# A change to a kernel

A Trainium2 kernel in Tile. Each change is traced through the code before it is run; then its result is given, and at the end why.

## The inputs

From the reference program:

~~~python
D_MODEL = 1024
BATCH = 1
SEQ = 256
DEPTH = 2
HEAD_DIM = 64
ATTN_HEADS = 8
ATTN_WIDTH = ATTN_HEADS * HEAD_DIM
GLA_HEADS = 4
GLA_DK = 64
GLA_DV = 128
GLA_K_WIDTH = GLA_HEADS * GLA_DK
GLA_V_WIDTH = GLA_HEADS * GLA_DV
GLA_GATE_RANK = 16
GLA_TAU = 16.0
GLA_CHUNK = 64
MIX_WIDTH = ATTN_WIDTH + GLA_V_WIDTH
IN_WIDTH = 3 * ATTN_WIDTH + 2 * GLA_K_WIDTH + 2 * GLA_V_WIDTH + GLA_GATE_RANK
D_FF = -(-8 * D_MODEL // (3 * 256)) * 256
ROPE_THETA = 500000.0
ROPE_DIM = HEAD_DIM // 4
DILATED_PATTERNS = ((128, 1), (512, 4), (2048, 16))
N_PATTERNS = len(DILATED_PATTERNS)
N_KEYS = DILATED_PATTERNS[0][0] // DILATED_PATTERNS[0][1] + 1
Q_BLOCK = 128
RMS_EPS = 1e-6
kernel_name = "hymba_dilated_gla_hybrid"
F32 = jnp.float32
_drawn_inputs = setup_inputs
def setup_inputs(seed: int = 0) -> dict:
    key = jax.random.key(seed)
    ks = jax.random.split(key, 16)
    L, D = DEPTH, D_MODEL
    def nrm(k, shape, fan_in):
        return jax.random.normal(k, shape, F32) * (fan_in ** -0.5)
    def gain(k, shape):
        return 1.0 + 0.05 * jax.random.normal(k, shape, F32)
    return {
        "x": jax.random.normal(ks[0], (BATCH, SEQ, D), F32),
        "mix_pre_norm": gain(ks[1], (L, D)),
        "mix_post_norm": gain(ks[2], (L, D)),
        "ffn_pre_norm": gain(ks[3], (L, D)),
        "ffn_post_norm": gain(ks[4], (L, D)),
        "w_in": nrm(ks[5], (L, D, IN_WIDTH), D),
        "gla_w_gate_up": nrm(ks[6], (L, GLA_GATE_RANK, GLA_K_WIDTH), GLA_GATE_RANK),
        "gla_b_gate": 0.1 * jax.random.normal(ks[7], (L, GLA_K_WIDTH), F32),
        "gla_out_norm": gain(ks[8], (L, GLA_V_WIDTH)),
        "attn_out_norm": gain(ks[9], (L, ATTN_WIDTH)),
        "w_out": nrm(ks[10], (L, MIX_WIDTH, D), MIX_WIDTH),
        "w_gate": nrm(ks[11], (L, D, D_FF), D),
        "w_up": nrm(ks[12], (L, D, D_FF), D),
        "w_down": nrm(ks[13], (L, D_FF, D), D_FF),
    }
def setup_inputs(seed=0):
    import zlib
    import numpy as np
    out = dict(_drawn_inputs(seed))
    spreads = {}
    factors = {}
    for name, (base, spread) in spreads.items():
        noise = np.random.default_rng([zlib.crc32(name.encode()), seed]).standard_normal(out[name].shape)
        drawn = base * np.exp(spread * noise) if base else spread * noise
        out[name] = __import__('jax').numpy.asarray(drawn.astype(out[name].dtype))
    for name, factor in factors.items():
        out[name] = (out[name] * factor).astype(out[name].dtype)
    return out
~~~

## The kernel

This version passes the check below. Parts that the changes do not touch are left out, as marked.

~~~python
import heapq
from contextlib import ExitStack
import numpy as np
import concourse.bacc as bacc
import concourse.bass as bass
import concourse.tile as tile
from concourse import mybir
from concourse._compat import with_exitstack
from concourse.bass_utils import run_bass_kernel_spmd
from concourse.masks import make_identity
F32 = mybir.dt.float32
R32 = mybir.dt.float32r
I32 = mybir.dt.int32
BF16 = mybir.dt.bfloat16
AF = mybir.ActivationFunctionType
ALU = mybir.AluOpType
PSUM = bass.MemoryType.PSUM
P = 128
S = 256
D = 1024
L = 2
H = 8
HD = 64
AW = 512
GH = 4
GDK = 64
GDV = 128
RANK = 16
CH = 64
IN_W = 3088
DFF = 2816
ROPE = 16
TAU = 16.0
EPS = 1e-6
NEG = -1e30
LEVELS = (16, 8, 4, 2, 1)
FF_CHUNKS = (512, 512, 512, 512, 384, 384)
NW = 9
NRAW = 4
NWARM = 4
UNITS0 = [(n, j) for n in ("aq", "ak", "gr", "gv", "av") for j in range(2)]
UNITS1 = [("gqk", 0), ("aq", 0), ("gqk", 1), ("aq", 1)] + UNITS0[2:]
BANKS = {"mm": 2, "tp": 2, "ac": 4}
SEM = 0.2
class Engine:
    def __init__(self, clock, name, eng):
        self.clock, self.name, self.eng = clock, name, eng
    def __getattr__(self, op):
        f = getattr(self.eng, op)
        def call(*args, **kw):
            aps = [a for a in args if isinstance(a, bass.AP)]
            ins = aps[1:] + [kw[k] for k in ("bias", "scale") if isinstance(kw.get(k), bass.AP)]
            outs = aps[:1]
            if isinstance(kw.get("accum_out"), bass.AP):
                outs.append(kw["accum_out"])
            elif op == "tensor_tensor_reduce":
                outs.append(ins.pop())
            if op == "matmul" and not kw.get("start"):
                ins.append(aps[0])
            self.clock.note(self.name, self.cost(op, aps, kw), ins, outs)
            return f(*args, **kw)
        return call
    def cost(self, op, aps, kw):
        n = 1
        for d in aps[0].shape[1:] if aps else ():
            n *= d
        if op in ("matmul", "transpose"):
# ... lines 68 to 70 left out
            if aps[1].dtype == R32:
                return max(n / 2400.0 + 0.003, cols / 1200.0)
            return 0.034 if n <= 32 else 2 * max(n / 1200.0, 0.4 * cols / 1200.0)
        if op == "dma_start":
            return n * 4 * aps[0].shape[0] / 360e3
# ... lines 76 to 83 left out
        if self.name == "Pool":
            return 0.55 if op == "tensor_tensor" else 0.1 + n / 960.0
        extra = 0.062 if op == "scalar_tensor_tensor" and len(aps) > 3 else 0.0
        return 0.068 + n / 960.0 + extra
class Clock:
    def __init__(self, nc):
        self.at = dict.fromkeys(("PE", "Act", "DVE", "Pool", "DMA"), 0.0)
        self.idle = 0.0
        self.queue = 0.5
# ... lines 93 to 96 left out
        self.slots = {}
# ... lines 98 to 100 left out
        self.count = 0
        self.pe = Engine(self, "PE", nc.tensor)
        self.act = Engine(self, "Act", nc.scalar)
        self.dve = Engine(self, "DVE", nc.vector)
        self.pool = Engine(self, "Pool", nc.gpsimd)
        self.dma = Engine(self, "DMA", nc.sync)
    @staticmethod
    def span(ap):
        pitch = ap.ap[0][0] or 1
        lo = ap.offset % pitch if pitch > 1 else ap.offset
        hi = lo + 1 + sum(abs(st) * (n - 1) for st, n in ap.ap[1:])
        return ap.tensor.name, lo, hi
    def ready(self, *aps):
        t = 0.0
        for ap in aps:
            name, lo, hi = self.span(ap)
            for l, h, e in self.writes.get(name, ()):
                if l < hi and lo < h:
                    t = max(t, e)
        return t
    def note(self, eng, cost, ins, outs):
        start = self.at[eng] if eng != "DMA" else 0.0
        for ap in outs:
            start = max(start, self.free.get(ap.tensor.name, 0.0))
        for ap in ins:
            r = self.ready(ap)
            start = max(start, r if eng == "PE" and ap in outs else r + SEM)
        if eng == "DMA":
            self.queue = max(self.queue, start, self.now()) + 0.47
# ... lines 130 to 137 left out
        self.at[eng] = end
        for b in banks:
            self.port[b] = (eng, end)
        for ap in ins + outs:
            self.last[ap.tensor.name] = end
        for ap in outs:
            name, lo, hi = self.span(ap)
            w = self.writes.setdefault(name, [])
            w[:] = [x for x in w if not (lo <= x[0] and x[1] <= hi)]
            w.append((lo, hi, end + (1.0 if eng == "DMA" else 0.0)))
    def tile(self, pool, shape, dtype, tag, bufs, name):
        slots = self.slots.setdefault(tag, [])
        free = 0.0
        while len(slots) >= bufs:
            done = [t for t in slots if t not in self.open]
            if done:
                t = min(done, key=lambda t: self.last.get(t, 0.0))
                slots.remove(t)
                free = self.last.get(t, 0.0) + SEM
                yield free
            else:
                yield self.now() + 0.1
        t = pool.tile(shape, dtype, tag=tag, bufs=bufs, name=name)
        slots.append(t.tensor.name)
        self.free[t.tensor.name] = free
        self.open.add(t.tensor.name)
        return t
    def close(self, *tiles):
        for t in tiles:
            self.open.discard(t.tensor.name)
    def after(self, new, old):
        self.free[new.tensor.name] = self.last.get(old.tensor.name, 0.0) + SEM
    def now(self):
        return max(self.at["PE"], self.idle)
    def spawn(self, gen, wake=0.0):
        self.count += 1
        heapq.heappush(self.tasks, (wake, self.count, gen))
    def settle(self):
        while True:
            for p in self.pumps:
                p()
            if not self.tasks or self.tasks[0][0] > self.now():
                return
            _, _, gen = heapq.heappop(self.tasks)
            wake = next(gen, None)
            if wake is not None:
                self.spawn(gen, wake)
    def run(self, main):
        for wake in main:
            while True:
                self.settle()
                if wake <= self.now():
                    break
                self.idle = min([wake, self.now() + 0.2] + [t[0] for t in self.tasks[:1]])
                self.idle = max(self.idle, self.now())
        while self.tasks:
            self.idle = max(self.now(), self.tasks[0][0])
            self.settle()
@with_exitstack
def trunk(ctx: ExitStack, tc: tile.TileContext, io: dict):
    nc = tc.nc
    const = ctx.enter_context(tc.tile_pool(name="const", bufs=1))
    wpool = ctx.enter_context(tc.tile_pool(name="wpool", bufs=NW))
    sb = ctx.enter_context(tc.tile_pool(name="sb", bufs=2))
    ps = ctx.enter_context(tc.tile_pool(name="ps", bufs=2, space=PSUM))
    ctx.enter_context(tc.manual_schedule())
    ck = Clock(nc)
    pe, act, dve, pool, dma, close = ck.pe, ck.act, ck.dve, ck.pool, ck.dma, ck.close
    def at(*aps):
        return ck.ready(*aps) + SEM
    def soon(*aps):
        return ck.ready(*aps) - 0.3
    def bank(tag, name):
        t = yield from ck.tile(ps, [P, 512], F32, tag, BANKS[tag], name)
        ck.port[t.tensor.name] = ("", 0.0)
        return t
    def t2(name):
        return ck.tile(sb, [P, 512], F32, "t2", 5, name)
    def wide(name):
        return ck.tile(sb, [P, D], F32, "wide", 2, name)
    def small(name, n=1):
        return sb.tile([P, n], F32, tag="small", bufs=20, name=name)
    queue = []
    def add(key, srcs, rows, n, g=None):
        step = max(1, 1056 // n)
        for k0 in range(0, rows, step):
            queue.append((key, k0, min(step, rows - k0), n, srcs, g))
    for l in range(L):
        w_in, w_out = io["w_in"][l], io["w_out"][l]
        add((l, "gqk"), [w_in[:, 1536:2048], w_in[:, 3072:3088]], 8, 528, 2 * l)
        for name, c0 in (("aq", 0), ("ak", 512), ("gr", 2560), ("gv", 2048), ("av", 1024)):
            add((l, name), [w_in[:, c0:c0 + 512]], 8, 512, 2 * l)
        add((l, "wo_g"), [w_out[512:1024, :]], 4, 1024)
        add((l, "wo_a"), [w_out[0:512, :]], 4, 1024)
        f0 = 0
        for c, fw in enumerate(FF_CHUNKS):
            add((l, "gate", c), [io["w_gate"][l][:, f0:f0 + fw]], 8, fw, 2 * l + 1)
            add((l, "up", c), [io["w_up"][l][:, f0:f0 + fw]], 8, fw, 2 * l + 1)
            if c:
                add((l, "down", c - 1), [io["w_down"][l][f0 - FF_CHUNKS[c - 1]:f0, :]],
                    FF_CHUNKS[c - 1] // P, 1024)
            f0 += fw
        last = len(FF_CHUNKS) - 1
        add((l, "down", last), [io["w_down"][l][f0 - FF_CHUNKS[last]:f0, :]],
            FF_CHUNKS[last] // P, 1024)
    where = {}
    for i, q in enumerate(queue):
        where.setdefault(q[0], []).append(i)
    raws, parts = [], []
    uses = [0] * len(queue)
    freed = [False] * len(queue)
    lows = [0]
    def load_next():
        key, k0, kk, n, srcs, g = queue[len(raws)]
        raw = wpool.tile([P, kk, n], F32, tag="raw", bufs=NRAW, name="raw")
        if len(raws) >= NRAW:
            ck.after(raw, raws[-NRAW])
        step = 1 if not raws else kk
        for k in range(0, kk, step):
            c0 = 0
            for src in srcs:
                w = src.shape[1]
                r0 = (k0 + k) * P
                dma.dma_start(raw[:, k:k + step, c0:c0 + w],
                              src[r0:r0 + step * P, :].rearrange("(k p) n -> p k n", p=P))
                c0 += w
        raws.append(raw)
    def split_next():
        key, k0, kk, n, srcs, g = queue[len(parts)]
        raw = raws[len(parts)]
        hi = wpool.tile([P, kk, n], R32, tag="wh", name="wh")
        lo = wpool.tile([P, kk, n], R32, tag="wl", name="wl")
        if len(parts) >= NW:
            for new, old in zip((hi, lo), parts[-NW]):
                ck.after(new, old)
        parts.append((hi, lo))
        ranges = [slice(0, kk)] if g is None else [slice(k, k + 1) for k in range(kk)]
        def run():
            for i, r in enumerate(ranges):
                gk = None if g is None else gcol[:, g * 8 + k0 + i:g * 8 + k0 + i + 1]
                yield ck.ready(raw[:, r, :]) - 0.1
                act.activation(hi[:, r, :], raw[:, r, :], AF.Copy, scale=1.0 if g is None else gk)
                yield soon(hi[:, r, :])
                if g is None:
                    dve.tensor_tensor(lo, raw, hi.bitcast(F32), op=ALU.subtract)
                else:
                    dve.scalar_tensor_tensor(lo[:, r, :], raw[:, r, :], gk,
                                             hi[:, r, :].bitcast(F32),
                                             op0=ALU.mult, op1=ALU.subtract)
            lows[0] += 1
        ck.spawn(run(), ck.now())
    def pump():
        while len(raws) < len(queue) and len(raws) < lows[0] + NRAW:
            load_next()
        i = len(parts)
        if (i < len(raws) and (i < NW or freed[i - NW]) and ck.ready(raws[i]) <= ck.now() + 0.2
                and ck.at["Act"] <= ck.now() + 0.5):
            split_next()
    def project(key, xt, outs, first=True, last=True, col_outer=False, only=None):
        idx = where[key]
        steps = []
        for i in idx:
            _, k0, kk, n, _, _ = queue[i]
            for k in range(kk):
                for o in range(len(outs)):
                    steps.append((o if col_outer else 0, i, k0, k, o))
        if col_outer:
            steps.sort()
        nk = sum(queue[i][2] for i in idx)
        cols, c = [], 0
        for o in outs:
            cols.append(slice(c, c + o.shape[-1]))
            c += o.shape[-1]
        if only is not None:
            steps = [t for t in steps if t[1] == idx[only]]
        left = {i: queue[i][2] * len(outs) for i in idx}
        for _, i, k0, k, o in steps:
            while lows[0] <= i:
                yield ck.now() + 0.2
            hi, lo = parts[i]
            xh, xl = xt[k0 + k]
            w_h, w_l = hi[:, k, cols[o]], lo[:, k, cols[o]]
            yield at(w_h, w_l, xh, xl)
            f = first and k0 + k == 0
            e = last and k0 + k == nk - 1
            pe.matmul(outs[o], xh, w_h, start=f, stop=False)
            pe.matmul(outs[o], xh, w_l, start=False, stop=False)
            pe.matmul(outs[o], xl, w_h, start=False, stop=e)
            left[i] -= 1
            if left[i] == 0:
                uses[i] += 1
                freed[i] = uses[i] == 2
    def gain(src, n, tag, bufs):
        t = sb.tile([P, n], F32, tag=tag, bufs=bufs, name=tag)
        dma.dma_start(t, bass.AP(tensor=src.tensor, offset=src.offset, ap=[[0, P], [1, n]]))
        return t
    gains = []
    for l in range(L):
        gains += [io["mix_post_norm"][l], io["ffn_post_norm"][l]]
    gtiles = {}
    def load_gain(i):
        if i < len(gains):
            gtiles[i] = gain(gains[i], D, "gain", 1)
    def rstd_of(parts_, n):
        v = small("var", n)
        if len(parts_) == 1:
            dve.tensor_scalar(v, parts_[0], EPS, None, op0=ALU.add)
        else:
            dve.scalar_tensor_tensor(v, parts_[0], EPS, parts_[1], op0=ALU.add, op1=ALU.add)
        r = small("rstd", n)
        pool.tensor_tensor(r, v, nhalf[:, :n], op=ALU.pow)
        return r
    def transpose_pe(src, t0, m, tp):
        for i in range(m):
            pe.transpose(tp[:, i * P:(i + 1) * P], src[:, (t0 + i) * P:(t0 + i + 1) * P], ident)
        return tp.rearrange("p (k t) -> p k t", t=P)[:, :m, :]
    def transpose_split(src, t0, m, j, name):
        hi = yield from ck.tile(sb, [P, 4, P], R32, f"xt{j}", 6, f"xh_{name}")
        lo = yield from ck.tile(sb, [P, 4, P], R32, f"xt{j}", 6, f"xl_{name}")
        tp = yield from bank("tp", f"tp_{name}")
        yield at(src[:, t0 * P:(t0 + m) * P])
        tv = transpose_pe(src, t0, m, tp)
        yield soon(tp)
        act.activation(hi[:, :m, :], tv, AF.Copy)
        dve.tensor_tensor(lo[:, :m, :], tv, hi[:, :m, :].bitcast(F32), op=ALU.subtract)
        close(tp)
        return [(hi[:, i, :], lo[:, i, :]) for i in range(m)]
    def close_x(xt):
        for hi, lo in xt:
            close(hi, lo)
    def pre_norm(j, out):
        xt = []
        for i in range(2):
            part = yield from transpose_split(h[j], 4 * i, 4, j, "x")
            xt += part
        out[j] = xt
        junk = yield from ck.tile(sb, [P, D], BF16, "t2", 5, "sq")
        yield soon(h[j])
        ms = small("ms")
        act.activation(junk, h[j], AF.Square, scale=1.0 / 32.0, accum_out=ms)
        close(junk)
        yield soon(ms)
        out[2][j] = rstd_of([ms], 1)
    def post_norm(j, banks, gi, then):
        g = gtiles[gi]
        ms, ts = [], []
        for i in range(2):
            t = yield from t2("pn")
            junk = yield from t2("sq")
            yield soon(banks[i])
            m = small("msh")
            act.activation(junk, banks[i], AF.Square, scale=1.0 / 32.0, accum_out=m)
            dve.tensor_tensor(t, banks[i], g[:, i * 512:(i + 1) * 512], op=ALU.mult)
            close(junk, banks[i])
            ms.append(m)
            ts.append(t)
        yield soon(*ms)
        r = rstd_of(ms, 1)
        yield soon(r)
        for i in range(2):
            c = slice(i * 512, (i + 1) * 512)
            dve.scalar_tensor_tensor(h[j][:, c], ts[i], r, h[j][:, c], op0=ALU.mult, op1=ALU.add)
            close(ts[i])
            if then is None:
                dma.dma_start(io["out"][0, j * P:(j + 1) * P, c], h[j][:, c])
        if j == 1:
            load_gain(gi + 1)
        if then is not None:
            yield from then
    def mixer(l, xin, xout):
        gi = 2 * l
        st = [dict() for _ in range(2)]
        mixed = [[None] * 8 for _ in range(2)]
        gup = sb.tile([RANK + 1, 256], F32, tag="gup", bufs=1, name="gup")
        g_attn = g_gla = None
        def row_gains():
            nonlocal g_gla
            dma.dma_start(gup[0:RANK, :], io["gla_w_gate_up"][l])
            dma.dma_start(gup[RANK:RANK + 1, :], io["gla_b_gate"][l:l + 1, :])
            g_gla = gain(io["gla_out_norm"][l], AW, "ghead", 1)
        def attn_gain():
            nonlocal g_attn
            g_attn = gain(io["attn_out_norm"][l], AW, "ghead", 1)
        def copy_out(src, j, t):
            while j not in xin[2]:
                yield ck.now() + 0.1
            yield soon(src, xin[2][j])
            act.activation(t, src, AF.Copy, scale=xin[2][j])
        def rows(hd):
            return slice((hd % 2) * GDK, (hd % 2 + 1) * GDK)
        def col(hd, t0):
            return (hd // 2) * P + t0
        def gla(j, qk):
            s = st[j]
            qks = yield from ck.tile(sb, [P, 529], F32, "qks", 1, "qks")
            pool.memset(qks[:, 528:529], 1.0)
            for i in range(2):
                yield from copy_out(qk[i][:, :264], j, qks[:, i * 264:(i + 1) * 264])
                close(qk[i])
            ltp = yield from bank("tp", "ltp")
            tp = yield from bank("tp", "tp_gqk")
            kq = yield from ck.tile(sb, [P, 512], F32, "kq", 2, "kq")
            yield at(qks)
            pe.transpose(ltp[0:RANK + 1, 0:P], qks[:, 512:529], ident)
            for i, c in enumerate((2, 3, 0, 1)):
                pe.transpose(tp[:, i * P:(i + 1) * P], qks[:, c * P:(c + 1) * P], ident)
            close(qks)
            lowt = sb.tile([RANK + 1, P], F32, tag="lowt", bufs=2, name="lowt")
            dve.tensor_copy(lowt, ltp[0:RANK + 1, 0:P])
            dve.tensor_copy(kq[:, 0:256], tp[:, 0:256])
            act.activation(kq[:, 256:512], tp[:, 256:512], AF.Copy, scale=GDK ** -0.5)
            close(ltp, tp)
            zb = yield from bank("tp", "z")
            yield at(lowt)
            for p in range(2):
                pe.matmul(zb[:, p * P:(p + 1) * P], gup[:, p * P:(p + 1) * P], lowt,
                          start=True, stop=True)
            z = zb[:, 0:256]
            e = sb.tile([P, 256], F32, tag="lsig", bufs=1, name="lsig")
# ... lines 457 to 463 left out
            b = yield from ck.tile(sb, [P, 256], F32, "decay", 1, "decay")
            dve.tensor_tensor_scan(b, scanm, e, 0.0, op0=ALU.mult, op1=ALU.add)
            b3 = b.rearrange("p (a t) -> p a t", t=P)
            exs = [None, None]
# ... lines 468 to 470 left out
            def ex(i):
                return exs[i // 4][:, i % 4, :]
            order = (32,) + LEVELS
            for i, ll in enumerate(order):
# ... lines 475 to 480 left out
                dve.tensor_tensor(ev[:, :, 1, :], bv[:, :, 1, :], ref, op=ALU.subtract)
                yield ck.at["DVE"] - 0.3
            yield soon(exs[0])
            act.activation(exs[0], exs[0], AF.Exp, scale=1.0 / TAU)
# ... lines 485 to 491 left out
            if j == 0:
                dve.tensor_tensor(xa[:, :, 0:CH], e64[:, :, 0:CH],
                                  bl1.to_broadcast([P, 2, CH]), op=ALU.add)
                dve.tensor_tensor(xa[:, :, CH:P], bl1.to_broadcast([P, 2, CH]),
                                  b3[:, :, CH:P], op=ALU.subtract)
            else:
                dve.tensor_copy(xa[:, :, 0:CH], b3[:, :, 0:CH])
                dve.tensor_tensor(xa[:, :, CH:P], b3[:, :, CH:P],
                                  bl0.to_broadcast([P, 2, CH]), op=ALU.add)
            close(b)
            yield soon(exs[1])
# ... lines 503 to 511 left out
            cross = sb.tile([P, 256], F32, tag=f"cross{j}", bufs=1, name=f"cross{j}")
# ... lines 513 to 556 left out
            dg = sb.tile([P, 2, 2, 32], F32, tag="dg", bufs=1, name="dg")
            pool.memset(dg, 0.0)
            if j == 1:
                s["pab"] = sb.tile([P, GH, P], F32, tag="pab", bufs=1, name="pab")
# ... lines 561 to 586 left out
        def gla_out(j, gv):
            s = st[j]
            t = sb.tile([P, 512], F32, tag="gv", bufs=2, name="gv")
# ... lines 590 to 612 left out
            dve.tensor_tensor(on, ob, s["gate"], op=ALU.mult)
# ... lines 614 to 622 left out
        def gate_of(j, gr):
            x = yield from t2("grs")
            e = sb.tile([P, 512], F32, tag="gate", bufs=2, name="gate")
# ... lines 626 to 641 left out
        kt = sb.tile([P, 4, 2 * P], F32, tag="kt", bufs=1, name="kt")
        def roped_t(j, src, dst):
# ... lines 644 to 650 left out
            a = sb.tile([P, H, ROPE], F32, tag="ra", bufs=1, name="ra")
            c = sb.tile([P, H, ROPE], F32, tag="rc", bufs=1, name="rc")
# ... lines 653 to 664 left out
        def attn_q(j, src):
            qt = sb.tile([P, 4, P], F32, tag="qt", bufs=2, name="qt")
            yield from roped_t(j, src, qt)
            st[j]["qt"] = qt
        def attn_k(j, src):
# ... lines 670 to 682 left out
            def one_group(gi, heads):
                sc = yield from bank("ac", "score")
                yield at(s["qt"], kt)
                for i, hd in enumerate(heads):
                    r = slice((hd % 2) * HD, (hd % 2 + 1) * HD)
                    pe.matmul(sc[:, i * nk:(i + 1) * nk], s["qt"][r, hd // 2, :],
                              kt[r, hd // 2, 0:nk], start=True, stop=True)
                pr = yield from ck.tile(sb, [P, 512], F32, "prob", 2, "prob")
                yield soon(sc)
                for i, hd in enumerate(heads):
                    c = slice(i * nk, (i + 1) * nk)
                    one = slice(hd, hd + 1)
                    dve.tensor_tensor_reduce(pr[:, c], sc[:, c], lc, -HD ** -0.5, -4.0 * NEG,
                                             ALU.add, ALU.min, nm[:, one])
                close(sc)
                for i, hd in enumerate(heads):
# ... lines 699 to 701 left out
                    act.activation(pr[:, c], pr[:, c], AF.Exp, bias=nm[:, one], scale=-1.0,
                                   accum_out=rs[:, one])
                tp = yield from bank("tp", "tp_prob")
                yield at(pr)
                for i in range(4):
                    pe.transpose(tp[:, i * P:(i + 1) * P], pr[:, i * P:(i + 1) * P], ident)
                close(pr)
                pt = yield from ck.tile(sb, [P, 512], F32, "ptile", 6, "ptile")
                yield soon(tp)
                if gi % 2:
                    dve.tensor_copy(pt, tp)
                else:
                    act.activation(pt, tp, AF.Copy)
                close(tp)
                for i, hd in enumerate(heads):
                    s["pts"][hd] = (pt, i * (j + 1))
            for gi, heads in enumerate(groups):
                ck.spawn(one_group(gi, heads), ck.now())
        def attn_v(j, src):
            s = st[j]
            t = sb.tile([P, 512], F32, tag="av", bufs=2, name="av")
            yield from copy_out(src, j, t)
            close(src)
            s["av"] = t
            ob = yield from bank("ac", "att_o")
            nb = j + 1
            for hd in range(H):
                while hd not in s["pts"]:
                    yield ck.now() + 0.1
                pt, i = s["pts"][hd]
                yield at(pt, t)
                c = slice(hd * HD, (hd + 1) * HD)
                for m in range(nb):
                    pe.matmul(ob[:, c], pt[:, (i + m) * P:(i + m + 1) * P],
                              st[m]["av"][:, c], start=(m == 0), stop=(m == nb - 1))
            close(*[pt for pt, _ in s["pts"].values()])
            ri = small("rinv", H)
# ... lines 739 to 753 left out
            yield soon(r)
            dve.tensor_scalar(on, on, r, None, op0=ALU.mult)
            mixed[j][0:4] = yield from transpose_split(on, 0, 4, j, "a")
            close(on)
        task = {"gqk": gla, "aq": attn_q, "ak": attn_k, "gr": gate_of, "gv": gla_out, "av": attn_v}
        def go(gen):
            ck.spawn(gen, ck.now())
        def pair_bank():
            a = yield from bank("mm", "gqk0")
            b = yield from bank("ac", "gqk1")
            return [a, b]
        def first_pair():
            outs = {}
            for part in range(4):
                for j in range(2):
                    while xin[j] is None:
                        yield ck.now() + 0.2
                    if j not in outs:
                        outs[j] = yield from pair_bank()
                    yield from project((l, "gqk"), xin[j], [o[:, :264] for o in outs[j]],
                                       only=part)
            for j in range(2):
                go(gla(j, outs[j]))
        def unit(name, j):
            while xin[j] is None:
                yield ck.now() + 0.2
            if name == "gqk":
                outs = yield from pair_bank()
                yield from project((l, name), xin[j], [o[:, :264] for o in outs])
                go(gla(j, outs))
            else:
                pb = yield from bank("mm", name)
                yield from project((l, name), xin[j], [pb])
                if name == "av":
                    close_x(xin[j])
                go(task[name](j, pb))
        if l:
            act.preload_act_table_set("natural_log_exp_and_others")
        row_gains()
        if l == 0:
            yield from first_pair()
        for name, j in UNITS1 if l else UNITS0:
            yield from unit(name, j)
        for j in range(2):
            bk = []
            for i in range(2):
                o = yield from bank("ac", f"wo{i}")
                bk.append(o)
            for part, lo in (("wo_g", 4), ("wo_a", 0)):
                while mixed[j][lo] is None:
                    yield ck.now() + 0.2
                yield from project((l, part), mixed[j][lo:lo + 4], bk, first=(lo == 4),
                                   last=(lo == 0))
                close_x(mixed[j][lo:lo + 4])
            go(post_norm(j, bk, gi, pre_norm(j, xout)))
    def ffn(l, xin, xout):
        gi = 2 * l + 1
        nch = len(FF_CHUNKS)
        acc = [None, None]
        hid = {}
        sgs = {}
        loaded = []
        def gate(c, j):
            while xin[j] is None:
                yield ck.now() + 0.2
            fw = FF_CHUNKS[c]
            gb = yield from bank("mm", "gate_ps")
            yield from project((l, "gate", c), xin[j], [gb[:, :fw]])
            ck.spawn(silu(c, j, gb), ck.now())
        def silu(c, j, gb):
            fw = FF_CHUNKS[c]
            sg = yield from t2("sg")
            while j not in xin[2]:
                yield ck.now() + 0.1
            yield soon(gb, xin[2][j])
            if not loaded:
                act.preload_act_table(AF.Silu)
                loaded.append(1)
            act.activation(sg[:, :fw], gb[:, :fw], AF.Silu, scale=xin[2][j])
            close(gb)
            sgs[c, j] = sg
        def up(c, j):
            fw = FF_CHUNKS[c]
            ub = yield from bank("mm", "up_ps")
            yield from project((l, "up", c), xin[j], [ub[:, :fw]])
            if c == nch - 1:
                close_x(xin[j])
            ck.spawn(hidden(c, j, ub), ck.now())
        def hidden(c, j, ub):
            m = FF_CHUNKS[c] // P
            while (c, j) not in sgs:
                yield ck.now() + 0.1
            sg = sgs[c, j]
            yield soon(ub, sg)
            dve.scalar_tensor_tensor(sg[:, :m * P], ub[:, :m * P], xin[2][j], sg[:, :m * P],
                                     op0=ALU.mult, op1=ALU.mult)
            close(ub)
            hid[c, j] = yield from transpose_split(sg, 0, m, j, "h")
            close(sg)
        def down(c, j):
            if acc[j] is None:
                acc[j] = []
                for i in range(2):
                    o = yield from bank("ac", f"dn{j}{i}")
                    acc[j].append(o)
            while (c, j) not in hid:
                yield ck.now() + 0.2
            yield from project((l, "down", c), hid[c, j], acc[j], first=(c == 0),
                               last=(c == nch - 1), col_outer=(c == nch - 1))
            close_x(hid[c, j])
        for c in range(nch):
            if c == 0:
                seq = [(gate, 0), (up, 0), (gate, 1), (up, 1)]
            else:
                seq = [(gate, 0), (gate, 1), (up, 0), (up, 1)]
            for part, j in seq:
                yield from part(c, j)
            if 0 < c < nch - 1:
                for j in range(2):
                    yield from down(c - 1, j)
        for j in range(2):
            yield from down(nch - 2, j)
            yield from down(nch - 1, j)
            then = pre_norm(j, xout) if l + 1 < L else None
            ck.spawn(post_norm(j, acc[j], gi, then), ck.now())
    act.preload_act_table_set("natural_log_exp_and_others")
    warm = sb.tile([P, P], F32, tag="kt", bufs=1, name="warm")
    dve.memset(warm, 0.0)
    nhalf = const.tile([P, 4], F32, name="nhalf")
    ident = const.tile([P, P], F32, name="ident")
    make_identity(nc, ident)
    pool.memset(nhalf, -0.5)
    gla_pt = []
    for j in range(2):
        t = const.tile([P, GH, P], F32, name=f"gla_pt{j}")
        pool.memset(t, 0.0)
        gla_pt.append(t)
    logc = const.tile([P, 3, P], F32, name="logc")
    rope = const.tile([P, 2, 2, ROPE], F32, name="rope")
    scanm = const.tile([P, 2 * P], F32, name="scanm")
    gmask = const.tile([P, len(LEVELS) + 1, 32], I32, name="gmask")
    h = [const.tile([P, D], F32, name=f"h{j}") for j in range(2)]
    grow = sb.tile([32, P], F32, tag="kq", bufs=2, name="grow")
    gcol = const.tile([P, 32], F32, name="gcol")
    for n in range(4):
        src = io[("mix_pre_norm", "ffn_pre_norm")[n % 2]][n // 2]
        dma.dma_start(grow[8 * n:8 * n + 8, :], src.rearrange("(k p) -> k p", p=P))
    for i in range(2):
        c = slice(i * 512, (i + 1) * 512)
        dma.dma_start(h[0][:, c], io["x"][0, 0:P, c])
        if i == 0:
            load_next()
    dma.dma_start(h[1], io["x"][0, P:2 * P, :])
    for _ in range(3):
        load_next()
    def start():
        wps = yield from bank("ac", "warm")
        for _ in range(NWARM):
            pe.matmul(wps[:, :P], warm, warm, start=True, stop=True)
        tp = yield from bank("tp", "tp_gain")
        yield at(grow)
        pe.transpose(tp[:, 0:32], grow, ident[0:32, 0:32])
        act.activation(gcol, tp[:, 0:32], AF.Copy)
        close(tp)
        ck.pumps.append(pump)
        for j in range(2):
            ck.spawn(pre_norm(j, xt), ck.now())
        yield at(h[0][:, 0:512]) + 1.0
        for _ in range(NWARM):
            pe.matmul(wps[:, :P], warm, warm, start=True, stop=True)
        close(wps)
        yield 20.0
        for t, name in ((rope, "rope"), (scanm, "scanm"), (logc, "logc"), (gmask, "gmask")):
            dma.dma_start(t, io[name])
        yield 60.0
        load_gain(0)
    xt = [None, None, {}]
    ck.spawn(start())
    def main():
        x = xt
        for l in range(L):
            xf = [None, None, {}]
            yield from mixer(l, x, xf)
            x = [None, None, {}]
            yield from ffn(l, xf, x)
    ck.run(main())
def tables():
    t = np.arange(S)
    dist = t[:, None] - t[None, :]
    mult = ((dist >= 0) & (dist <= 128)).astype(np.float64)
    mult += (dist >= 0) & (dist % 4 == 0) & (dist <= 512)
    mult += (dist >= 0) & (dist % 16 == 0) & (dist <= 2048)
    lc = np.where(mult > 0, 8.0 * np.log(np.maximum(mult, 1.0)), NEG).astype(np.float32)
    logc = np.stack([lc[:P, :P], lc[P:, :P], lc[P:, P:]], axis=1)
    half = ROPE // 2
    inv = np.float32(500000.0) ** (-(np.arange(half, dtype=np.float32) * np.float32(2.0))
                                   / np.float32(ROPE))
    ang = t.astype(np.float32)[:, None] * inv.astype(np.float32)[None, :]
    cos, sin = np.cos(ang), np.sin(ang)
    rope = np.stack([np.concatenate([cos, cos], 1), np.concatenate([-sin, sin], 1)], axis=1)
    rope = rope.reshape(2, P, 2, ROPE).transpose(1, 0, 2, 3).astype(np.float32)
    scanm = np.ones((P, 2 * P), np.float32)
    scanm[:, ::CH] = 0.0
    s = np.arange(32)[:, None]
    u = np.arange(32)[None, :]
    ms = [(s // (2 * ll) == u // (2 * ll)) & (s % (2 * ll) < ll) & (u % (2 * ll) >= ll)
          for ll in LEVELS] + [s == u]
    gmask = np.tile(np.stack(ms, axis=1), (4, 1, 1)).astype(np.int32)
    return {"logc": logc, "rope": rope, "scanm": scanm, "gmask": gmask}
def kernel(**inputs):
    arrays = {k: np.ascontiguousarray(np.asarray(v)) for k, v in inputs.items()}
    arrays.update({k: np.ascontiguousarray(v) for k, v in tables().items()})
    nc = bacc.Bacc("TRN2", target_bir_lowering=False, num_devices=1)
    io = {}
    for k, v in arrays.items():
        io[k] = nc.dram_tensor(k, v.shape, mybir.dt.from_np(v.dtype), kind="ExternalInput").ap()
    io["out"] = nc.dram_tensor("out_0_dram", arrays["x"].shape, F32, kind="ExternalOutput").ap()
    with tile.TileContext(nc) as tc:
        trunk(tc, io)
    if not nc.is_finalized():
        nc.finalize()
    r = run_bass_kernel_spmd(nc, [arrays], core_ids=[0])
    return r.results[0]["out_0_dram"]
~~~

## The check

Each version is built for the chip and then run in the instruction-level simulator with its race detector on. The run must end, and the outputs must be finite and agree with the reference within bounds. A version can fail by a data race, a semaphore race, a deadlock, NaN or inf, wrong values, a read of memory that it has not written, or a refusal by the build. The simulator fills memory that was never written with NaN and refuses most reads of bytes that still belong to an earlier tile. Tile gives a tile its slot at its first write; tiles of one tag take their slots in the order in which the code first writes them, while other ready work may be reordered; a deadlock over slots is found when the kernel is built.

## Change 1, to the kernel above

~~~diff
--- before.py
+++ after.py
@@ -37,8 +37,9 @@
 FF_CHUNKS = (512, 512, 512, 512, 384, 384)
 NW = 9
 NRAW = 4
-NWARM = 4
-UNITS0 = [(n, j) for n in ("aq", "ak", "gr", "gv", "av") for j in range(2)]
+NWARM = (6, 2)
+NSTEP = 3
+UNITS0 = [(n, j) for n in ("gqk", "ak", "gr", "gv", "av") for j in range(2)]
 UNITS1 = [("gqk", 0), ("aq", 0), ("gqk", 1), ("aq", 1)] + UNITS0[2:]
 BANKS = {"mm": 2, "tp": 2, "ac": 4}
 SEM = 0.2
@@ -224,15 +225,18 @@
             queue.append((key, k0, min(step, rows - k0), n, srcs, g))
     for l in range(L):
         w_in, w_out = io["w_in"][l], io["w_out"][l]
-        add((l, "gqk"), [w_in[:, 1536:2048], w_in[:, 3072:3088]], 8, 528, 2 * l)
-        for name, c0 in (("aq", 0), ("ak", 512), ("gr", 2560), ("gv", 2048), ("av", 1024)):
-            add((l, name), [w_in[:, c0:c0 + 512]], 8, 512, 2 * l)
+        for name in ("gqk", "aq", "ak", "gr", "gv", "av") if l else ("aq", "gqk", "ak", "gr", "gv", "av"):
+            if name == "gqk":
+                add((l, name), [w_in[:, 1536:2048], w_in[:, 3072:3088]], 8, 528, l)
+            else:
+                c0 = {"aq": 0, "ak": 512, "gr": 2560, "gv": 2048, "av": 1024}[name]
+                add((l, name), [w_in[:, c0:c0 + 512]], 8, 512, l)
         add((l, "wo_g"), [w_out[512:1024, :]], 4, 1024)
         add((l, "wo_a"), [w_out[0:512, :]], 4, 1024)
         f0 = 0
         for c, fw in enumerate(FF_CHUNKS):
-            add((l, "gate", c), [io["w_gate"][l][:, f0:f0 + fw]], 8, fw, 2 * l + 1)
-            add((l, "up", c), [io["w_up"][l][:, f0:f0 + fw]], 8, fw, 2 * l + 1)
+            add((l, "gate", c), [io["w_gate"][l][:, f0:f0 + fw]], 8, fw, L + l)
+            add((l, "up", c), [io["w_up"][l][:, f0:f0 + fw]], 8, fw, L + l)
             if c:
                 add((l, "down", c - 1), [io["w_down"][l][f0 - FF_CHUNKS[c - 1]:f0, :]],
                     FF_CHUNKS[c - 1] // P, 1024)
@@ -252,7 +256,7 @@
         raw = wpool.tile([P, kk, n], F32, tag="raw", bufs=NRAW, name="raw")
         if len(raws) >= NRAW:
             ck.after(raw, raws[-NRAW])
-        step = 1 if not raws else kk
+        step = 1 if len(raws) < NSTEP else kk
         for k in range(0, kk, step):
             c0 = 0
             for src in srcs:
@@ -315,6 +319,8 @@
             while lows[0] <= i:
                 yield ck.now() + 0.2
             hi, lo = parts[i]
+            while xt[k0 + k] is None:
+                yield ck.now() + 0.1
             xh, xl = xt[k0 + k]
             w_h, w_l = hi[:, k, cols[o]], lo[:, k, cols[o]]
             yield at(w_h, w_l, xh, xl)
@@ -354,8 +360,8 @@
     def transpose_split(src, t0, m, j, name):
         hi = yield from ck.tile(sb, [P, 4, P], R32, f"xt{j}", 6, f"xh_{name}")
         lo = yield from ck.tile(sb, [P, 4, P], R32, f"xt{j}", 6, f"xl_{name}")
+        yield at(src[:, t0 * P:(t0 + m) * P])
         tp = yield from bank("tp", f"tp_{name}")
-        yield at(src[:, t0 * P:(t0 + m) * P])
         tv = transpose_pe(src, t0, m, tp)
         yield soon(tp)
         act.activation(hi[:, :m, :], tv, AF.Copy)
@@ -371,6 +377,15 @@
             part = yield from transpose_split(h[j], 4 * i, 4, j, "x")
             xt += part
         out[j] = xt
+        yield from row_factor(j, out)
+    def first_x(j, out):
+        out[j] = [None] * 8
+        for i in range(2):
+            part = yield from transpose_split(h[j], 4 * i, 4, j, "x")
+            out[j][4 * i:4 * i + 4] = part
+        yield 11.0
+        yield from row_factor(j, out)
+    def row_factor(j, out):
         junk = yield from ck.tile(sb, [P, D], BF16, "t2", 5, "sq")
         yield soon(h[j])
         ms = small("ms")
@@ -410,8 +425,9 @@
         mixed = [[None] * 8 for _ in range(2)]
         gup = sb.tile([RANK + 1, 256], F32, tag="gup", bufs=1, name="gup")
         g_attn = g_gla = None
-        def row_gains():
+        def row_gains(wake):
             nonlocal g_gla
+            yield wake
             dma.dma_start(gup[0:RANK, :], io["gla_w_gate_up"][l])
             dma.dma_start(gup[RANK:RANK + 1, :], io["gla_b_gate"][l:l + 1, :])
             g_gla = gain(io["gla_out_norm"][l], AW, "ghead", 1)
@@ -769,11 +785,10 @@
                     while xin[j] is None:
                         yield ck.now() + 0.2
                     if j not in outs:
-                        outs[j] = yield from pair_bank()
-                    yield from project((l, "gqk"), xin[j], [o[:, :264] for o in outs[j]],
-                                       only=part)
+                        outs[j] = yield from bank("mm", "aq")
+                    yield from project((l, "aq"), xin[j], [outs[j]], only=part)
             for j in range(2):
-                go(gla(j, outs[j]))
+                go(attn_q(j, outs[j]))
         def unit(name, j):
             while xin[j] is None:
                 yield ck.now() + 0.2
@@ -789,12 +804,18 @@
                 go(task[name](j, pb))
         if l:
             act.preload_act_table_set("natural_log_exp_and_others")
-        row_gains()
         if l == 0:
+            go(row_gains(9.0))
             yield from first_pair()
+        else:
+            go(row_gains(0.0))
         for name, j in UNITS1 if l else UNITS0:
             yield from unit(name, j)
+        while "p" not in st[1]:
+            yield ck.now() + 0.2
         for j in range(2):
+            while mixed[j][4] is None:
+                yield ck.now() + 0.2
             bk = []
             for i in range(2):
                 o = yield from bank("ac", f"wo{i}")
@@ -893,38 +914,48 @@
     scanm = const.tile([P, 2 * P], F32, name="scanm")
     gmask = const.tile([P, len(LEVELS) + 1, 32], I32, name="gmask")
     h = [const.tile([P, D], F32, name=f"h{j}") for j in range(2)]
-    grow = sb.tile([32, P], F32, tag="kq", bufs=2, name="grow")
-    gcol = const.tile([P, 32], F32, name="gcol")
-    for n in range(4):
-        src = io[("mix_pre_norm", "ffn_pre_norm")[n % 2]][n // 2]
-        dma.dma_start(grow[8 * n:8 * n + 8, :], src.rearrange("(k p) -> k p", p=P))
-    for i in range(2):
+    gcol = const.tile([P, 4 * 8], F32, name="gcol")
+    def grow_of(name):
+        t = sb.tile([2 * 8, P], F32, tag="kq", bufs=2, name="grow")
+        dma.dma_start(t, io[name].rearrange("l (k p) -> (l k) p", p=P))
+        return t
+    def load_x(j, i):
         c = slice(i * 512, (i + 1) * 512)
-        dma.dma_start(h[0][:, c], io["x"][0, 0:P, c])
-        if i == 0:
-            load_next()
-    dma.dma_start(h[1], io["x"][0, P:2 * P, :])
-    for _ in range(3):
+        dma.dma_start(h[j][:, c], io["x"][0, j * P:(j + 1) * P, c])
+    load_x(0, 0)
+    grow = grow_of("mix_pre_norm")
+    load_next()
+    load_x(1, 0)
+    load_next()
+    load_x(0, 1)
+    load_x(1, 1)
+    for _ in range(2):
         load_next()
+    def gain_t(grow, c0):
+        tp = yield from bank("tp", "tp_gain")
+        yield at(grow)
+        pe.transpose(tp[:, 0:16], grow, ident[0:16, 0:16])
+        act.activation(gcol[:, c0:c0 + 16], tp[:, 0:16], AF.Copy)
+        close(tp)
     def start():
         wps = yield from bank("ac", "warm")
-        for _ in range(NWARM):
+        for _ in range(NWARM[0]):
             pe.matmul(wps[:, :P], warm, warm, start=True, stop=True)
-        tp = yield from bank("tp", "tp_gain")
-        yield at(grow)
-        pe.transpose(tp[:, 0:32], grow, ident[0:32, 0:32])
-        act.activation(gcol, tp[:, 0:32], AF.Copy)
-        close(tp)
+        yield from gain_t(grow, 0)
         ck.pumps.append(pump)
         for j in range(2):
-            ck.spawn(pre_norm(j, xt), ck.now())
-        yield at(h[0][:, 0:512]) + 1.0
-        for _ in range(NWARM):
+            ck.spawn(first_x(j, xt), ck.now())
+        yield at(h[0][:, 0:512]) + 0.1
+        for _ in range(NWARM[1]):
             pe.matmul(wps[:, :P], warm, warm, start=True, stop=True)
         close(wps)
-        yield 20.0
-        for t, name in ((rope, "rope"), (scanm, "scanm"), (logc, "logc"), (gmask, "gmask")):
+        for t, name, wake in ((rope, "rope", 8.0), (scanm, "scanm", 14.0), (logc, "logc", 16.0),
+                              (gmask, "gmask", 18.0)):
+            yield wake
             dma.dma_start(t, io[name])
+        fgrow = grow_of("ffn_pre_norm")
+        yield 40.0
+        yield from gain_t(fgrow, 16)
         yield 60.0
         load_gain(0)
     xt = [None, None, {}]
~~~

### Trace

1. Hunks in order.
 - Constants: `NWARM` becomes a tuple, `NSTEP` is new, `UNITS0` starts with `gqk`.
 - Weight queue: layer 0 loads `aq` before `gqk`; gain indices become `l` and `L + l`.
 - `load_next`: the first three raw tiles load one row block per DMA.
 - `project`: polls while an operand entry is `None`.
 - `transpose_split`: the wait on `src` moves ahead of the `tp` bank.
 - `pre_norm` is split; `first_x` fills `out[j]` by halves and delays `row_factor` to 11.0.
 - `row_gains` becomes a generator; `first_pair` does `aq` in two `mm` banks.
 - Before `wo`, polls on `st[1]["p"]` and `mixed[j][4]`.
 - Prologue: `grow` is now two [16,128] tiles of tag `kq` (bufs 2): `grow` at the start, `fgrow` after the tables. x loads are halved and table DMAs get their own wakes.

2. Do the gain columns agree? `io[name].rearrange("l (k p) -> (l k) p", p=P)` on (2, 1024) gives 16 rows of 128, strides 1024 = 8·128, so the merge is regular. `gain_t(grow, 0)` writes gcol 0..15: layer 0 at 0..7, layer 1 at 8..15. `gain_t(fgrow, 16)` writes 16..31. `split_next` reads `g * 8 + k0 + i`: mix l=1 starts at 8, ffn l=0 at 16, ffn l=1 at 24. The numbering is consistent. The transpose is fp32, [16,128] against `ident[0:16, 0:16]`, output `tp[:, 0:16]`: legal shapes.

3. Is gcol 16..31 written before its first reader is emitted? The first is `(0, "gate", 0)`. Layer 0 has 6·4 = 24 chunks before `wo_g` and `wo_a` (1056//1024 = 1 row block each, 4+4), so gate is chunk 32. Splitting it needs `freed[23]`, the last `av` chunk, for both j. A 512-wide unit costs about 8·3·0.216 = 5.2 us of PE time, and twelve such units end well past 40, when `gain_t(fgrow, 16)` is emitted. Ordered in practice by `freed[i - NW]`.

4. First units. `first_pair`, part 0, j=0: `outs[0] = bank("mm")`, k=0,1 against aq chunk 0; part 0, j=1 takes the second `mm` bank. Part 2 (k=4,5) meets `None` until the second half is transposed, and `while xt[k0 + k] is None` yields. Part 3 ends with `stop`. Then `attn_q` is spawned for both; `unit("gqk", 0)` needs an `mm` bank, released when the copy runs after `row_factor` at 11.0. `ck.tile` yields meanwhile, so no wait is circular. `UNITS1` still lists gqk and aq for layer 1.

5. Table DMAs and their readers. rope is issued at 8.0; the `attn_q` scale `xin[2][j]` appears only after 11.0 (roped_t is partly left out). scanm is issued at 14.0. x (1 MB), aq (2.1 MB) and gqk (2.2 MB) at 360e3 bytes/us take about 14.6 us, so `gla` reaches the scan after roughly 18. `row_gains(9.0)` writes `gup` before that too. These close on the clock figures.

6. The poll `while "p" not in st[1]`: the write of that key lies in left-out lines of `gla`, so it is not judged. The `mixed[j][4]` poll before the `ac` banks only delays allocation.

7. Warm and `kt`: the last use of `warm` is in `start()` after h[0]'s first half; `kt` is first written by `attn_k`, units later. `wps` is closed directly after. No conflict.

8. The `kq` tag. Who occupies it? `t = sb.tile([2 * 8, P], F32, tag="kq", bufs=2, name="grow")` calls the pool directly, so `ck.slots["kq"]` never hears of it. `gla` asks `ck.tile(sb, [P, 512], F32, "kq", 2, "kq")`, and the clock counts only its own tiles. In the old code `grow` was transposed before any `gla`, so its slot was already free. Now `fgrow` is first written right after the 18.0 wake (`fgrow = grow_of("ffn_pre_norm")`), and its only reader follows `yield 40.0`. It therefore occupies a slot from about 18 until about 40.

9. Run the tag by hand. `grow` takes one slot and is released by its transpose at the start. gqk weights land near 17, so the j=0 projection ends near 18 to 19. `gla(0)` then writes kq0 near 19 or 20, and fgrow is written about the same time. Either order uses both slots: one for fgrow, one for kq0. Unit `gqk`, j=1 is next: 8·2·3 matmuls of 0.113 us, about 5.4 us, so `gla(1)` reaches `dve.tensor_copy(kq[:, 0:256], tp[:, 0:256])` near 25. The clock sees only kq0 in `slots["kq"]`, one of two, and grants kq1 without a yield. This is a third live tile over two slots, if kq0 is still needed.

10. Is kq0 finished by then? After kq0's copies, `gla(0)` still does the z matmuls, the log-sigmoid, the scan, the loop over `order` (six levels on DVE), then `Exp` over `exs[0]` and `exs[1]`, then the cross terms. The two exponentials over wide tiles alone cost over 2 us of Act, and the loop several us of DVE. The readers of kq0 are in left-out lines. The keys and queries it holds can only meet the exponentials after these are made, which puts them at about 6 us or more after its write. kq1's write comes about 5.5 us after kq0's. The overlap is very likely, though the exact readers are unprinted.

11. What does the wait do? Suppose kq1 is given kq0's slot. `ctx.enter_context(tc.manual_schedule())` keeps the emitted order, so kq1's `tensor_copy` stands on DVE ahead of `gla(0)`'s remaining DVE work. That work must run before kq0 can be released. The Trainium skill (PSUM page) states that VectorE's queue is strict FIFO, so DVE waits for itself.

12. Suppose instead kq1 gets fgrow's slot. It then waits for the PE transpose in `gain_t(fgrow, 16)`, emitted near 40. In front of it on PE likely stand the ak and gr projections and the transposes of `attn_k`, which need DVE results emitted after the blocked copy. The Trainium skill (TensorE page) says matmuls start in program order, so the PE cannot bring that transpose forward. This is also a cycle. Only if the builder moved the later ready work ahead would it open.

13. Remaining places, briefly. `NSTEP` only cuts DMAs into disjoint slices of `raw`. Four `load_next` calls match `NRAW`. In `transpose_split` the `src` readiness was computed before the bank, and Tile orders the actual accesses.

14. Weighing. Indices, shapes, banks and table order hold up. The untracked `fgrow` in `kq`, held over 18 to 40 while two `gla` tiles want the same two slots, is the fault met first. It should surface as a slot cycle when the kernel is built. The residual doubt is the unprinted lifetime of kq0 and any reordering. The forecast is a deadlock.

Verdict before the run: it deadlocks (chance of passing: 24 in 100).

### Result

The version deadlocked.

~~~text
DeadlockException: Deadlock detected!
Tile kq_510 (needed by I-538, InstTensorCopy from kernel.py::62) is waiting for a slot of tag 'kq' (without tag= or offset=, a tile's tag is its name) of pool 'sb' (bufs=2); all of that tag's slots are held by grow_283, kq_406.
Tile raw_566 (needed by I-567, InstDMACopy from kernel.py::62) is waiting for a slot of tag 'raw' (without tag= or offset=, a tile's tag is its name) of pool 'wpool' (bufs=4); all of that tag's slots are held by raw_413, raw_458, raw_502, raw_518.
Tile tp_gain_612 (needed by I-613, InstMatmult from kernel.py::62) is waiting for a slot of tag 'tp' of pool 'ps' (bufs=2); all of that tag's slots are held by tp_gqk_509, z_551.
If the tiles on a line above must be live at the same time, raise bufs= for their tag or give some of them another tag.
  line 1002, in kernel: with tile.TileContext(nc) as tc:
~~~

## Trying a fix

Steps 8 to 12 found this fault: `grow_283` is the `fgrow` tile and `kq_406` the first `gla` tile, which fill `bufs=2`, so `kq_510` waits. `tp_gain_612`, the bank for the transpose that frees `grow_283`, waits behind `tp_gqk_509` and `z_551`.

~~~diff
--- before.py
+++ after.py
@@ -917,5 +917,5 @@
     gcol = const.tile([P, 4 * 8], F32, name="gcol")
     def grow_of(name):
-        t = sb.tile([2 * 8, P], F32, tag="kq", bufs=2, name="grow")
+        t = sb.tile([2 * 8, P], F32, tag="gain", bufs=1, name="grow")
         dma.dma_start(t, io[name].rearrange("l (k p) -> (l k) p", p=P))
         return t
~~~

`kq` is left to `gla`. The `gain` slot serves `grow`, `fgrow` and `load_gain(0)` in turn: `start()` emits each transpose before the next load, so one slot suffices, and 512 bytes fit in a slot sized for `D` floats. No SBUF is added. Remaining risks are the write of `gcol` 16 to 31 before the gate weights read it, and a race or second slot cycle in the new unit order that the first fault hid. Chance of passing: 84 in 100.

The patched version passed the check.

The run confirms that with `kq` left to `gla` the slot cycle is gone and that no second fault stood behind it in the check; the patched version was not run on a chip. The patch cures the fault and keeps the late `fgrow` load. It adds two waits over the one `gain` slot: `load_gain(0)` now waits for the transpose of `fgrow`, and `fgrow`'s load for that of `grow`. Shortening `yield 40.0` is another possible place, untested.

## Why change 1 failed

The rule: a tile of a tag can be first written only once a slot is free, and a slot comes free only after its holder's last use. Here that use, the transpose of `fgrow`, needed a bank whose release likely stood behind the blocked copy.

Before the change, `grow` was the only tile outside the clock's count in `kq`. It was transposed in `start()` before any `gla` was spawned, so both slots were open to `gla`.

On a chip. The build stops while the instructions are being ordered, so no program exists and nothing reaches a chip.

The trace in hindsight. The forecast was right. Steps 8 and 9 decided it: `fgrow` unseen by the clock, and three live tiles over two slots. The result settles step 10's doubt: the first `gla` tile still held its slot when the second was wanted.

Step 12 blames the work "In front of it on PE", whereas the message shows the transpose of `fgrow` without a `tp` slot. Steps 10 and 11 rested on left-out readers of kq0, as step 10 says.

Recounted: 24 chunks before `wo_g`, gate at 32, `freed[23]`, and 48 matmuls of 0.113 us (5.4 us) hold. Step 5's "about 14.6 us" is about 14.7. The patched version left unchanged the parts in which steps 2 to 7 found no fault, and it passed the check.

To carry over. When a long-lived tile borrows a tag whose other users are granted by the kernel's own bookkeeping, check that the bookkeeping counts it, or that its last reader is emitted before the tag's slots run out. Follow that reader's own slots too, here the `tp` banks.
